# A change to a kernel

A Trainium2 kernel in raw Bass. Each change is traced through the code before it is run; then its result is given, and at the end why.

## The inputs

From the reference program:

~~~python
D_MODEL = 1024
BATCH = 1
SEQ = 128
DEPTH = 2
DEC_BATCH = 1
DEC_SEQ = 1024
PAST_LEN = 128
GRID_W = 64
EPS = 1e-6
N_BRANCH = 3
FN_WIDTH = D_MODEL // 4
FN_GROUPS = 4
POOL_WINDOWS = (2, 4, 8, 16)
POOL_WIDTH = D_MODEL // 4
POOL_GC = POOL_WIDTH // len(POOL_WINDOWS)
N_HEADS = 8
QK_NOPE = D_MODEL // 16
QK_ROPE = D_MODEL // 32
V_DIM = D_MODEL // 16
Q_RANK = D_MODEL // 4
KV_RANK = D_MODEL // 8
ATT_WIDTH = N_HEADS * V_DIM
ROPE_THETA = 10000.0
Q_BLOCK = 128
IN_SIZES = (FN_WIDTH, FN_WIDTH, POOL_WIDTH, POOL_WIDTH, Q_RANK, KV_RANK, QK_ROPE, ATT_WIDTH, N_BRANCH * D_MODEL)
IN_WIDTH = sum(IN_SIZES)
kernel_name = "hybrid_fourier_pool_mla_diffusion_step"
_drawn_inputs = setup_inputs
def setup_inputs(seed: int = 0) -> dict:
    key = jax.random.key(seed)
    ks = jax.random.split(key, 24)
    f32 = jnp.float32
    def nrm(k, shape, s):
        return jax.random.normal(k, shape, f32) * s
    return {
        'x_prompt': nrm(ks[0], (BATCH, SEQ, D_MODEL), 1.0),
        'x_sample': nrm(ks[1], (DEC_BATCH, DEC_SEQ, D_MODEL), 1.0),
        'cache_ckv': nrm(ks[2], (DEC_BATCH, DEPTH, PAST_LEN, KV_RANK), 1.0),
        'cache_krope': nrm(ks[3], (DEC_BATCH, DEPTH, PAST_LEN, QK_ROPE), 1.0),
        'c': nrm(ks[4], (DEC_BATCH, D_MODEL), 1.0),
        'c_ctx': nrm(ks[5], (D_MODEL,), 1.0),
        'norm_g': 1.0 + nrm(ks[6], (DEPTH, D_MODEL), 0.02),
        'w_mod': nrm(ks[7], (DEPTH, D_MODEL, 3 * D_MODEL), 0.5 * D_MODEL ** -0.5),
        'b_mod': nrm(ks[8], (DEPTH, 3 * D_MODEL), 0.01),
        'w_in': nrm(ks[9], (DEPTH, D_MODEL, IN_WIDTH), D_MODEL ** -0.5),
        'pool_w': nrm(ks[10], (DEPTH, len(POOL_WINDOWS), POOL_GC, POOL_GC), POOL_GC ** -0.5),
        'pool_scale': 1.0 + nrm(ks[11], (DEPTH, POOL_WIDTH), 0.02),
        'q_norm_g': 1.0 + nrm(ks[12], (DEPTH, Q_RANK), 0.02),
        'w_q_up': nrm(ks[13], (DEPTH, Q_RANK, N_HEADS * (QK_NOPE + QK_ROPE)), Q_RANK ** -0.5),
        'kv_norm_g': 1.0 + nrm(ks[14], (DEPTH, KV_RANK), 0.02),
        'w_kv_up': nrm(ks[15], (DEPTH, KV_RANK, N_HEADS * (QK_NOPE + V_DIM)), KV_RANK ** -0.5),
        'w_br_a': nrm(ks[16], (DEPTH, FN_WIDTH, D_MODEL), FN_WIDTH ** -0.5),
        'w_br_b': nrm(ks[17], (DEPTH, POOL_WIDTH, D_MODEL), POOL_WIDTH ** -0.5),
        'w_br_c': nrm(ks[18], (DEPTH, ATT_WIDTH, D_MODEL), ATT_WIDTH ** -0.5),
        'w_out': nrm(ks[19], (DEPTH, D_MODEL, D_MODEL), D_MODEL ** -0.5),
        'final_norm_g': 1.0 + nrm(ks[20], (D_MODEL,), 0.02),
    }
def setup_inputs(seed=0):
    import zlib
    import numpy as np
    out = dict(_drawn_inputs(seed))
    spreads = {}
    factors = {'cache_ckv': 8.0,
     'cache_krope': 8.0,
     'norm_g': 2.944,
     'b_mod': 3.979,
     'pool_scale': 8.0,
     'q_norm_g': 8.0,
     'w_q_up': 2.746,
     'kv_norm_g': 2.918,
     'final_norm_g': 2.947}
    for name, (base, spread) in spreads.items():
        noise = np.random.default_rng([zlib.crc32(name.encode()), seed]).standard_normal(out[name].shape)
        drawn = base * np.exp(spread * noise) if base else spread * noise
        out[name] = __import__('jax').numpy.asarray(drawn.astype(out[name].dtype))
    for name, factor in factors.items():
        out[name] = (out[name] * factor).astype(out[name].dtype)
    return out
~~~

## The kernel

This version passes the check below. Parts that the changes do not touch are left out, as marked.

~~~python
import numpy as np
from concourse import mybir
from concourse.alu_op_type import AluOpType as ALU
F32 = mybir.dt.float32
F32R = mybir.dt.float32r
ACT = mybir.ActivationFunctionType
AX = mybir.AxisListType
P = 128
D = 1024
DEPTH = 2
SEQ = 128
LAT = 1024
PAST = 128
TOK = LAT + SEQ
TT = TOK // P
KF = D // P
CH = 384
NCH = TOK // CH
CT = CH // P
HEADS = 8
NOPE, ROPE, VDIM = 64, 32, 64
QR, KVR = 256, 128
KEYS = LAT + PAST + SEQ
KS = KEYS // P
EPS = 1e-6
# ... lines 26 to 32 stand in the diff
SAMPLE0, PROMPT0, POOLW = PAD, PAD + LAT + 2 * PAD, LAT + SEQ + 4 * PAD
KVW = 224
def make_tables():
    n = np.arange(P)
    def cs(r, length, scale):
        ang = 2 * np.pi * ((n[:, None] * (8 * n[None, :] + r)) % length) / length if length == LAT \
# ... lines 39 to 61 left out
    half = ROPE // 2
    freqs = (10000.0 ** (-np.arange(0, half, 2, dtype=np.float32) / half)).astype(np.float32)
# ... lines 64 to 76 left out
    for g, w in enumerate(WINDOWS):
        rows = slice(64 * (g % 2), 64 * (g % 2) + 64)
        for e, (start, length) in enumerate(((0, LAT), (LAT - PAD, LAT), (0, SEQ), (SEQ - PAD, SEQ))):
# ... lines 80 to 85 left out
def bank_plan():
    phases = []
    def add(layer, name, first, banks, count):
        phases.append(((layer, name), first, banks, count))
    add(0, "vec", 6, 1, 1)
    add(0, "mod", 0, 6, 16)
# ... lines 92 to 98 stand in the diff
        add(l, "seq", 6, 2, 12)
        add(l, "chan", 0, 6, 6)
        add(l, "pool", 0, 6, 6)
        add(l, "attn", 6, 2, len(attention_items()))
        add(l, "score", 0, 5, HEADS * (3 * TT - 2))
        add(l, "mixed", 5, 1, HEADS * GROUPS)
# ... lines 105 to 131 left out
K_CHUNKS = ((0, 512), (512, 1024), (1024, 1280))
# ... lines 133 to 157 left out
VALUE_PARTS = ((0, 9), (9, 10))
# ... lines 159 to 178 left out
def attention_items():
# ... lines 180 to 184 left out
    return {key: n for n, key in enumerate(order)}
def hybrid_step(nc, x_prompt, x_sample, cache_ckv, cache_krope, c, c_ctx, norm_g, w_mod, b_mod, w_in,
# ... lines 187 to 190 left out
    class Region:
        def __init__(self, start, size):
            self.at, self.end = start, start + size
        def put(self, name, shape, dt=F32):
            t = nc.alloc_sbuf_tensor_at(name, [P] + shape, dt, offset=self.at)
            self.at += (4 * int(np.prod(shape)) + 31) // 32 * 32
            assert self.at <= self.end, name
            return t
# ... lines 199 to 205 stand in the diff
        return Region(*starts[name])
    const = Region(at, 229344 - at)
    ident = const.put("ident", [P])
    ones = const.put("ones", [P])
    q_scale = const.put("q_scale", [TOK])
    rope_at = const.at
    rope = const.put("rope", [2, 8, ROPE])
    rot_tmp = const.put("rot_tmp", [8, ROPE])
    r = Region(rope_at, 3072)
    rinvT = r.put("sum_inv_rows", [2, 2 * P])
    mixed_out = r.put("mixed_out", [2 * P])
    r = Region(rope_at, 3072)
# ... lines 218 to 226 left out
    ssq = const.put("ssq", [CT])
    root = const.put("root", [CT])
    rinv = const.put("rinv", [CT])
    lat_ssq = const.put("lat_ssq", [2 * TT])
# ... lines 231 to 235 left out
    rowsum = const.put("rowsum", [2])
    sum_inv = const.put("sum_inv", [2])
    qtmp_at = const.at
    qtmp = const.put("q_value", [2, CH])
    r = Region(qtmp_at, 1536)
    gq_rows = r.put("gq_rows", [QR])
# ... lines 242 to 247 stand in the diff
    XL = r.put("xn_low", [KF, TOK], F32R)
    r = region("xy")
    qhatT = r.put("qhatT", [2, TOK])
    V = r.put("values", [KS, HEADS * VDIM])
    kT = r.put("kT", [2, 2, KEYS], F32R)
    dft_at = r.at
    qT = r.put("qT", [2, 2, TOK], F32R)
    P0 = r.put("probs0", [TOK])
    r = Region(dft_at, starts["xy"][0] + SZ_XY - dft_at)
# ... lines 257 to 259 left out
    H = region("r2").put("rows", [TT, D])
    Y = region("r2").put("merged", [KF, TOK])
    r = region("r2")
    atok = r.put("fourier_in", [TT, 256])
    winA = Region(r.at, 4 * TT * QR).put("winA", [POOLW])
    qlat = r.put("qlat", [TT, QR])
    winB = Region(r.at, 4 * 9 * KVW).put("winB", [POOLW])
    kvk = r.put("kvk", [KS, KVW])
    binp = r.put("pool_in", [2, POOLW])
    r = region("r2")
    PT = r.put("probsT", [2, 2, 9, 2 * P], F32R)
    ws = region("ws").put("split_ws", [2, 2, KF, P], F32R)
    r = region("ws")
    dft_sd = r.put("dft_sd", [8, 256])
    U = r.put("dft_u", [8, 256])
    r = region("ws")
# ... lines 276 to 284 stand in the diff
    wkv = r.put("wkv", [HEADS * P])
    ckvT = r.put("ckvT", [KEYS])
    wq = r.put("wq_head", [2, 2, P])
    r = region("s")
    xhat = r.put("xhat", [CT, D])
    vtmp = r.put("xn_value", [3, CH])
    r = region("s")
# ... lines 292 to 294 left out
    diag = Region(qtmp_at, 4 * 2 * CH).put("diag", [4, P])
    r = region("ws")
    vec_rows = r.put("vec_rows", [P])
    mod_flat = r.put("mod_flat", [16, P])
    PS = nc.alloc_psum_tensor("ps", [P, 8, 512], F32)
    sems = {}
    def S(name):
        if name not in sems:
            sems[name] = nc.alloc_semaphore(name)
        return sems[name]
    bank_full = [S(f"bank_full{b}") for b in range(8)]
    bank_free = [S(f"bank_free{b}") for b in range(8)]
    raw_in = [S(f"raw_in{s}") for s in range(4)]
    SMALL = 16 * 13
    attn = attention_items()
    def item(l, phase, n):
        first, banks, start = plan[(l, phase)]
        return first + n % banks, start[n % banks] + n // banks
    def pe_takes(pe, l, phase, n):
        b, use = item(l, phase, n)
# ... lines 315 to 317 left out
    def filled(eng, l, phase, n):
        b, use = item(l, phase, n)
        eng.wait_ge(bank_full[b], use + 1)
        return b
    def read_out(eng, l, phase, n):
        b, use = item(l, phase, n)
        eng.wait_ge(bank_free[b], use + 1)
    units = []
    unit_at = {}
    def unit(key, srcs, split, release):
        unit_at[key] = len(units)
        units.append((srcs, split, release))
    n_split = 0
    split_plan = []
    last_in = {}
    def split_unit(key, srcs, dest, release):
        nonlocal n_split
        unit(key, srcs, n_split, None)
# ... lines 336 to 352 stand in the diff
            for n in (later(u) if l == 0 else ()):
                lm, m = LATER[n]
                unit(("later", n), [(0, KF, wcols(w_mod, lm, m * P))], None, (16 * (n + 1),))
# ... lines 356 to 368 stand in the diff
        h, j = divmod(m, TT)
        if j == 8:
            return PTp[:, part:part + 1, :]
        return PT[:, (j // 2) % 2, part, 3 * gg:3 * gg + 3, (j % 2) * P:(j % 2) * P + P]
    def pair_values(pair, k0, k1):
        return V[:, k0:k1, pair * P:(pair + 1) * P].rearrange("p k (h v) -> p k h v", h=2)
# ... lines 375 to 377 left out
    def arrived(eng, n):
        eng.wait_ge(raw_in[n % 4], arrived_at[n])
    def load_units(sp, lo, hi):
        for n in range(lo, hi):
            srcs = units[n][0]
            if n >= 4:
                _, k, release = units[n - 4]
                if k is not None:
                    sp.wait_ge(S("split_low"), k + 1)
                elif len(release) == 1:
                    sp.wait_ge(S("mod_sum"), release[0])
# ... lines 389 to 395 stand in the diff
    def rows_arrived(eng, ch, times):
        eng.wait_ge(S(f"rows_in{ch}"), 16 * CT * times)
    def low_done(eng, n):
        eng.wait_ge(S("xn_low_even"), (n + 1) // 2)
        if n // 2:
# ... lines 401 to 410 left out
    def _(sp):
        sp.dma_start(ident[:], tab["ident"]).then_inc(S("ident_in"), 16)
        for row, src in ((0, b_mod[0].rearrange("(r p) -> r p", p=P)), (24, b_mod[1].rearrange("(r p) -> r p", p=P)),
# ... lines 414 to 417 left out
            sp.dma_start(vec_rows[row:row + src.shape[0], :], src).then_inc(S("vec_in"), 16)
        xs = x_sample[0].rearrange("(t p) d -> p t d", p=P)
        def load_rows(t):
            sp.dma_start(H[:, t, :], xs[:, t, :] if t < 8 else x_prompt[0]).then_inc(S(f"rows_in{t // CT}"), 16)
        load_units(sp, 0, 6)
        for t in range(CT):
            load_rows(t)
            load_units(sp, 6 + 3 * t, 9 + 3 * t)
        load_units(sp, 15, unit_at[("tok", 0, 2)])
        for dst, src in ((q_scale, "q_scale"), (edge, "edge"), (pool_mat, "vec_zero")):
            sp.dma_start(dst[:], tab[src]).then_inc(S("const_in"), 16)
        for t in range(CT, 2 * CT):
            load_rows(t)
        load_units(sp, unit_at[("tok", 0, 2)], unit_at[("tok", 0, 4)])
        for t in range(2 * CT, TT):
            load_rows(t)
        for l in range(DEPTH):
            for ch in range(NCH):
                low_done(sp, KF * ((l * NCH) + ch + 1))
                sl = slice(ch * CH, (ch + 1) * CH)
                sp.dma_start(park_hi[:, :, sl], XH[:, :, sl].bitcast(F32)).then_inc(S("parked"), 16)
                sp.dma_start(park_lo[:, :, sl], XL[:, :, sl].bitcast(F32)).then_inc(S("parked"), 16)
                if ch == 0:
                    load_units(sp, unit_at[("tok", l, 4)], unit_at[("tok", l, 5)] + 1)
            sp.dma_start(gq_rows[:], q_norm_g[l:l + 1, :].broadcast_to([P, QR])).then_inc(S("small_in"), 16)
            sp.dma_start(gkv_rows[:], kv_norm_g[l:l + 1, :].broadcast_to([P, KVR])).then_inc(S("small_in"), 16)
# ... lines 444 to 446 left out
            sp.dma_start(kvk[:, 8, 0:KVR], cache_ckv[0, l]).then_inc(S("small_in"), 16)
            for off in (128, 160, 192):
                sp.dma_start(kvk[:, 8, off:off + ROPE], cache_krope[0, l]).then_inc(S("small_in"), 16)
# ... lines 450 to 456 left out
            load_units(sp, unit_at[("feat", l, 0)], unit_at[("feat", l, 9)] + 1)
            sp.wait_ge(S("lat_ready"), l + 1)
            sp.dma_start(new_ckv[0, l], kvk[:, 9, 0:KVR]).then_inc(S("stored"), 16)
            sp.dma_start(new_krope[0, l], kvk[:, 9, KVR:KVR + ROPE]).then_inc(S("stored"), 16)
            sp.wait_ge(S("parked"), 16 * 6 * (l + 1))
            filled(sp, l, "feat", 29)
# ... lines 463 to 468 left out
            def back(full, parked, k0, k1, name, ch=None):
                sl = slice(0, TOK) if ch is None else slice(ch * CH, (ch + 1) * CH)
                sp.dma_start(full[:, k0:k1, sl].bitcast(F32), parked[:, k0:k1, sl]).then_inc(S(name), 16)
            filled(sp, l, "score", (HEADS - 1) * (3 * TT - 2) - 1)
            sp.wait_ge(S("v_ready"), HEADS * (l + 1))
            back(XH, park_hi, 0, KF, "xn_back")
            back(XL, park_lo, 3, 4, "xn_back")
            filled(sp, l, "score", HEADS * (3 * TT - 2) - 1)
            back(XL, park_lo, 0, 3, "xn_back")
            back(XL, park_lo, 4, 6, "xn_back")
            filled(sp, l, "attn", attn[("t", TILES - 2, 2)])
            for ch in range(NCH):
                back(XL, park_lo, 6, KF, f"xn_back{ch}", ch)
# ... lines 482 to 489 left out
            for t in range(TT):
                if l == 0:
                    src = xs[:, t, :] if t < 8 else x_prompt[0]
                else:
                    src = rows_mid[:, t, :]
                sp.dma_start(H[:, t, :], src).then_inc(S(f"rows_in{t // CT}"), 16)
            if l + 1 == DEPTH:
                sp.dma_start(finalB[:], final_norm_g.rearrange("(a d) -> a d", a=1).broadcast_to([P, D])).then_inc(S("final_in"), 16)
            hi = unit_at[("tok", l + 1, 3)] + 1 if l + 1 < DEPTH else len(units)
            load_units(sp, unit_at[("out", l, 4)], hi)
            if l + 1 < DEPTH:
                for t in range(TT):
                    sp.wait_ge(S("rows_added"), 4 * TT * l + 3 * TT + t + 1)
                    sp.dma_start(rows_mid[:, t, :], H[:, t, :]).then_inc(S(f"mid_out{t // CT}"), 16)
# ... lines 504 to 510 left out
    @block.scalar
    def _(act):
        a = nc.scalar
        def split_high(key):
            k = split_k[key]
            n, dest, free_after = split_plan[k]
# ... lines 517 to 523 stand in the diff
                if l == 0:
                    rows_arrived(act, ch, 1)
                else:
                    act.wait_ge(S("rows_added"), 4 * TT * (l - 1) + 3 * TT + t + 1)
                a.activation(xhat[:, tt, :], H[:, t, :], ACT.Square, accum_out=ssq[:, tt:tt + 1])\
                    .then_inc(S("squares"), 1)
        def norm_roots(l, ch):
            if ch:
                filled(act, l, "norm", ch * KF - 1)
            squares(l, ch)
            act.wait_ge(S("mean_sq"), l * NCH + ch + 1)
            a.activation(root[:], ssq[:], ACT.Sqrt).then_inc(S("roots"), 1)
        def norm_values(l, ch, f0, f1):
            for f in range(f0, f1):
# ... lines 538 to 544 left out
                for i, (cond, c0, c1) in enumerate(parts):
                    ins = a.activation(vtmp[:, n % 3, c0:c1], PS[:, b, c0:c1], ACT.Identity,
# ... lines 547 to 549 left out
        read_out(act, 0, "vec", 0)
        for cond in range(2):
            a.activation(silu_c[:, :, cond], vecT[:, 68 + 8 * cond:76 + 8 * cond], ACT.Silu).then_inc(S("silu_c"), 1)
        norm_roots(0, 0)
        split_high(("tok", 0, 0))
        norm_values(0, 0, 0, 4)
        split_high(("tok", 0, 1))
# ... lines 557 to 592 stand in the diff
                    a.activation(lat_root[:], lat_ssq[:], ACT.Sqrt).then_inc(S("lat_root"), 1)
                if 1 <= u < 9:
                    split_high(("feat", l, u + 1))
                for ch in range(NCH):
                    b = filled(act, l, "feat", 3 * u + ch)
                    if u < 2:
                        if ch == 0:
                            act.wait_ge(S("pads"), l + 1)
                        for cond, c0, c1 in cond_parts(ch):
                            o = SAMPLE0 + ch * CH if cond == 0 else PROMPT0 - c0
                            ins = a.activation(binp[:, u, o + c0:o + c1], PS[:, b, c0:c1], ACT.Copy)
# ... lines 604 to 608 left out
            for n in range(6):
                b = filled(act, l, "turn", n)
                kt, ch = n // 3, n % 3
                a.activation(qhatT[:, kt, ch * CH:(ch + 1) * CH], PS[:, b, 0:CH], ACT.Copy).then_inc(bank_free[b], 1)
            for s in range(KS):
                b = filled(act, l, "val", s)
                a.activation(V[:, s, :], PS[:, b, :], ACT.Copy).then_inc(bank_free[b], 1)
            for n in range(12):
                b = filled(act, l, "seq", n)
                a.activation(XR[:, n % 2, :, n // 2, :], PS[:, b, 0:256].rearrange("p (c m) -> p c m", c=2),
                             ACT.Copy).then_inc(bank_free[b], 1)
# ... lines 620 to 630 left out
            def turned_high(m, gg):
# ... lines 632 to 642 left out
                ins = a.activation(turned_place(m, gg, 0), PS[:, b, 0:n * P].rearrange("p (k c) -> p k c", k=n), ACT.Copy)
                if gg == n - 1:
# ... lines 645 to 649 left out
                    ins = a.activation(sums_place(m), PS[:, b, CH:CH + P], ACT.Copy)
                ins.then_inc(S("pt_high"), 1)
            def lift(hh, gr):
# ... lines 653 to 659 left out
                a.activation(mixed_out[rows, 0:w], PS[lows, b, 0:w], ACT.Copy).then_inc(S("lifted"), 1)
            def beside_high(kind, h, i):
                if kind == "q":
                    sl = slice(i * CH, (i + 1) * CH)
                    read_out(act, l, "attn", attn[(kind, h, i)])
                    if h >= 2 and i == 0:
                        filled(act, l, "score", (h - 1) * (3 * TT - 2) - 1)
                    a.activation(qT[:, h % 2, 0, sl], qtmp[:, i % 2, :], ACT.Copy).then_inc(S("q_high"), 1)
                elif kind == "k":
                    b = filled(act, l, "attn", attn[(kind, h, i)])
                    c0, c1 = K_CHUNKS[i]
                    a.activation(kT[0:NOPE, h % 2, 0, c0:c1], PS[0:NOPE, b, 0:c1 - c0], ACT.Copy)\
                        .then_inc(S("k_high"), 1)
            def values_high(pair, part):
                k0, k1 = VALUE_PARTS[part]
                if pair:
                    filled(act, l, "mixed", 2 * pair * GROUPS - 2 + part)
                else:
                    for n in (KS - 2, KS - 1):
                        read_out(act, l, "val", n)
                    filled(act, l, "seq", 11)
                a.activation(vh[:, k0:k1, 0:4:3, :], pair_values(pair, k0, k1), ACT.Copy).then_inc(S("v_high"), 1)
# ... lines 682 to 704 left out
            split_high(("gate", l, 0))
            split_high(("gate", l, 1))
            def y_high(ch, j):
# ... lines 708 to 712 left out
                a.activation(XH[:, j, sl], Y[:, j, sl], ACT.Copy).then_inc(S("y_high"), 1)
            for n in range(24):
                for ch in range(NCH):
                    b = filled(act, l, "gate", 3 * n + ch)
                    if 3 * n + ch >= 3:
                        read_out(act, l, "branch", 3 * n + ch - 3)
                    a.activation(sig[:, ch, :], PS[:, b, 0:CH], ACT.Sigmoid).then_inc(bank_free[b], 1)
                    if n == 23:
                        if ch == 0:
                            filled(act, l, "branch", 68)
                            split_high(("out", l, 0))
                            split_high(("out", l, 1))
                        for j in range(KF - 1):
                            y_high(ch, j)
                if n + 2 < 24:
                    split_high(("gate", l, n + 2))
# ... lines 729 to 731 left out
            for u in (2, 3):
                split_high(("out", l, u))
            for u in range(4, 8):
                split_high(("out", l, u))
            if l + 1 < DEPTH:
                split_high(("tok", l + 1, 0))
                split_high(("tok", l + 1, 1))
                norm_roots(l + 1, 0)
                norm_values(l + 1, 0, 0, KF)
            else:
                for ch in range(NCH):
                    act.wait_ge(S("roots"), DEPTH * NCH + ch)
                    squares(DEPTH, ch)
                    act.wait_ge(S("mean_sq"), DEPTH * NCH + ch + 1)
                    a.activation(root[:], ssq[:], ACT.Sqrt).then_inc(S("roots"), 1)
    @block.gpsimd
    def _(pool):
        g = nc.gpsimd
        def split_low(key):
            k = split_k[key]
# ... lines 752 to 758 stand in the diff
                pool.wait_ge(S("xn_high"), n + 1)
                sl = slice(ch * CH, (ch + 1) * CH)
                g.tensor_tensor(XL[:, f, sl], vtmp[:, (ch * KF + f) % 3, :], XH[:, f, sl].bitcast(F32),
                                ALU.subtract).then_inc(S("xn_low_even"), 1)
        g.memset(ones[:], 1.0).then_inc(S("ones"), 1)
        split_low(("tok", 0, 0))
        norm_low(0, 0, 0, 4)
        split_low(("tok", 0, 1))
# ... lines 767 to 775 stand in the diff
            for i, (o, w) in enumerate(((0, PAD), (SAMPLE0 + LAT, 2 * PAD), (PROMPT0 + SEQ, PAD))):
                ins = g.memset(binp[:, :, o:o + w], 0.0)
            ins.then_inc(S("pads"), 1)
            for u in range(2, 10):
                split_low(("feat", l, u))
            filled(pool, l, "turn", 13)
            for kt in range(2):
                read_out(pool, l, "feat", 3 * kt + 2)
# ... lines 784 to 803 left out
            def values_low(pair, part):
# ... lines 805 to 807 left out
                k0, k1 = VALUE_PARTS[part]
                g.tensor_tensor(vh[:, k0:k1, 1:3, :], pair_values(pair, k0, k1), vh[:, k0:k1, 0:4:3, :].bitcast(F32),
                                ALU.subtract).then_inc(S("v_ready"), 1)
            def q_low(h, i):
# ... lines 812 to 815 left out
                g.tensor_tensor(qT[:, h % 2, 1, sl], qtmp[:, i % 2, :], qT[:, h % 2, 0, sl].bitcast(F32), ALU.subtract)\
                    .then_inc(S("q_low"), 1)
            def gated(hh, gr):
# ... lines 819 to 827 left out
                g.tensor_tensor(x, sums, x, ALU.mult).then_inc(S("scaled"), 1)
                pool.wait_ge(S("scaled"), l * HEADS * GROUPS + G + 1)
                read_out(pool, l, "mixed", G)
                g.tensor_tensor(x, mixed_out[rows, 0:w], x, ALU.mult).then_inc(S("gated"), 1)
            read_out(pool, l, "feat", 29)
# ... lines 833 to 847 left out
            split_low(("gate", l, 0))
            split_low(("gate", l, 1))
            for j in range(KF):
                for b in range(3):
                    if 3 * j + b == 23:
                        split_low(("out", l, 0))
                        split_low(("out", l, 1))
                        for ch in range(NCH):
                            for jj in range(0, KF, 2):
                                sl = slice(ch * CH, (ch + 1) * CH)
                                pool.wait_ge(S("y_high"), l * NCH * KF + Y_PIECES.index((ch, jj)) + 1)
                                g.tensor_tensor(XL[:, jj, sl], Y[:, jj, sl], XH[:, jj, sl].bitcast(F32), ALU.subtract)\
                                    .then_inc(S("y_low_even"), 1)
                    if b:
                        for ch in range(NCH):
                            q = 6 * j + (b - 1) * 3 + ch
                            sl = slice(ch * CH, (ch + 1) * CH)
                            read_out(pool, l, "branch", (3 * j + b) * 3 + ch)
                            if b == 1:
                                read_out(pool, l, "branch", 3 * j * 3 + ch)
# ... lines 868 to 874 left out
            for u in (2, 3):
                split_low(("out", l, u))
            for p in range(4):
                for t in range(TT):
                    n = p * TT + t
                    if l + 1 < DEPTH and p == 3 and t in (1, 2):
                        split_low(("tok", l + 1, t - 1))
                    if t == 5 and p in (0, 1):
                        split_low(("out", l, 4 + 2 * p))
                        split_low(("out", l, 5 + 2 * p))
                    read_out(pool, l, "out", n)
                    if p == 0:
                        rows_arrived(pool, t // CT, l + 2)
                    dst = H[:, t, p * 256:(p + 1) * 256]
                    g.tensor_tensor(dst, dst, tmpw[:, n % 2, :], ALU.add).then_inc(S("rows_added"), 1)
                    if l + 1 < DEPTH and p == 3 and t in NORM_IN_OUT:
                        norm_low(l + 1, *NORM_IN_OUT[t])
    @block.vector
    def _(dve):
        v = nc.vector
        def norm_scale(l, ch, final=False):
            gch = l * NCH + ch
            dve.wait_ge(S("squares"), CT * (gch + 1))
            v.tensor_scalar(ssq[:], ssq[:], 1.0 / D, EPS, ALU.mult, ALU.add).then_inc(S("mean_sq"), 1)
# ... lines 899 to 903 left out
            for tt in range(CT):
                t = ch * CT + tt
                if final:
                    v.scalar_tensor_tensor(H[:, t, :], H[:, t, :], rinv[:, tt:tt + 1], finalB[:], ALU.mult,
                                           ALU.mult).then_inc(S("y_rows"), 1)
                else:
                    v.tensor_scalar(xhat[:, tt, :], H[:, t, :], rinv[:, tt:tt + 1], None, ALU.mult)\
                        .then_inc(S("xhat"), 1)
        def norm_dve(l, ch, f0=0, f1=KF):
            for f in range(f0, f1):
                n = ch * KF + f
                read_out(dve, l, "norm", n)
                if l and f == 0:
                    filled(dve, l - 1, "out", 3 * TT + ch * CT + CT - 1)
                sl = slice(ch * CH, (ch + 1) * CH)
                v.tensor_copy(XH[:, f, sl], vtmp[:, n % 3, :]).then_inc(S("xn_high"), 1)
                if f % 2:
                    dve.wait_ge(S("xn_high"), l * NCH * KF + n + 1)
                    v.tensor_tensor(XL[:, f, sl], vtmp[:, n % 3, :], XH[:, f, sl].bitcast(F32), ALU.subtract)\
                        .then_inc(S("xn_low_odd"), 1)
        def later_modulation(n):
# ... lines 925 to 930 left out
            read_out(dve, 0, *later_item(n))
            v.tensor_tensor(modT[:, l % 2, m, :], mod_pair[:], vecT[:, 24 * l + m:24 * l + m + 1].broadcast_to([P, 2]),
                            ALU.add).then_inc(S("mod_ready"), 1)
        def mod_products(n):
            nu = unit_at[("later", n)]
            arrived(dve, nu)
            for k in range(KF):
                for cond in range(2):
                    acc = mod_sums[:, n % 2, cond, :]
                    w = raw[:, nu % 4, k, :]
                    if k == 0:
                        v.tensor_scalar(acc, w, silu_c[:, k, cond:cond + 1], None, ALU.mult).then_inc(S("mod_sum"), 1)
                    else:
                        dve.wait_ge(S("mod_sum"), 16 * n + 2 * k + cond - 1)
                        v.scalar_tensor_tensor(acc, w, silu_c[:, k, cond:cond + 1], acc, ALU.mult, ALU.add)\
                            .then_inc(S("mod_sum"), 1)
        def scales(l):
            for cond in range(2):
                ins = v.scalar_tensor_tensor(scaleT[:, :, cond], modT[:, l % 2, 8:16, cond], 1.0,
                                             vecT[:, 48 + 8 * l:56 + 8 * l], ALU.add, ALU.mult)
# ... lines 951 to 953 left out
        read_out(dve, 0, "vec", 0)
# ... lines 955 to 962 left out
        read_out(dve, 0, "modt", 0)
        scales(0)
        norm_dve(0, 0)
        for l in range(DEPTH):
            for ch in (1, 2):
                norm_scale(l, ch)
                norm_dve(l, ch)
            dve.wait_ge(S("small_in"), SMALL * (l + 1))
# ... lines 971 to 987 stand in the diff
            kr = kvk[:, 0:8, KVR:KVR + ROPE]
            kr1 = kvk[:, 0:8, KVR + ROPE:KVR + 2 * ROPE]
            for hf in range(2):
                for a2 in range(2):
                    o = 16 * a2 + 8 * hf
                    oo = 16 * a2 + 8 * (1 - hf)
                    v.tensor_tensor(rot_tmp[:, :, o:o + 8], kr[:, :, oo:oo + 8], rope[:, 1, :, o:o + 8], ALU.mult)\
                        .then_inc(S("rope_rot"), 1)
            v.tensor_tensor(kr1, kr, rope[:, 0], ALU.mult).then_inc(S("rope_rot"), 1)
            dve.wait_ge(S("rope_rot"), 6 * l + 5)
            v.tensor_tensor(kr1, kr1, rot_tmp[:], ALU.add).then_inc(S("rope_rot"), 1)
            dve.wait_ge(S("rope_rot"), 6 * l + 6)
            v.tensor_copy(kvk[:, 0:8, KVR + 2 * ROPE:KVW], kr1)
            for o in (160, 192):
                v.tensor_copy(kvk[:, 9, o:o + ROPE], kvk[:, 9, KVR:KVR + ROPE])
# ... lines 1003 to 1005 left out
            for t in range(TT):
                v.scalar_tensor_tensor(qlat[:, t, :], qlat[:, t, :], lat_rinv[:, t:t + 1], gq_rows[:], ALU.mult, ALU.mult)
            for t in range(TT):
                s = t if t < 8 else 9
                ins = v.scalar_tensor_tensor(kvk[:, s, 0:KVR], kvk[:, s, 0:KVR], lat_rinv[:, TT + t:TT + t + 1],
                                             gkv_rows[:], ALU.mult, ALU.mult)
            ins.then_inc(S("lat_ready"), 1)
            filled(dve, l, "feat", 29)
# ... lines 1014 to 1019 left out
            half = 0.5 ** 0.5
            v.tensor_tensor(ss, atok[:, 0:4, :], atok[:, 4:8, :], ALU.add).then_inc(S("dft8"), 1)
            v.tensor_tensor(dd, atok[:, 0:4, :], atok[:, 4:8, :], ALU.subtract).then_inc(S("dft8"), 1)
            dve.wait_ge(S("dft8"), 8 * l + 2)
            v.tensor_tensor(atok[:, 0:2, :], ss[:, 0:2], ss[:, 2:4], ALU.add).then_inc(S("dft8"), 1)
            v.tensor_tensor(U[:, 4], ss[:, 0], ss[:, 2], ALU.subtract)
            v.tensor_tensor(U[:, 5], ss[:, 3], ss[:, 1], ALU.subtract)
            v.tensor_tensor(atok[:, 2], dd[:, 1], dd[:, 3], ALU.subtract).then_inc(S("dft8"), 1)
# ... lines 1028 to 1030 left out
            v.tensor_tensor(U[:, 1], atok[:, 0], atok[:, 1], ALU.subtract)
            v.scalar_tensor_tensor(U[:, 2], atok[:, 2], half, dd[:, 0], ALU.mult, ALU.add)
            v.scalar_tensor_tensor(U[:, 6], atok[:, 2], -half, dd[:, 0], ALU.mult, ALU.add).then_inc(S("dft8"), 1)
            v.scalar_tensor_tensor(U[:, 3], atok[:, 3], -half, dd[:, 2], ALU.mult, ALU.subtract).then_inc(S("dft8"), 1)
            v.scalar_tensor_tensor(U[:, 7], atok[:, 3], -half, dd[:, 2], ALU.mult, ALU.add).then_inc(S("dft8"), 1)
            for n in range(4):
# ... lines 1037 to 1042 left out
                for u in range(2):
                    ins = v.tensor_tensor(kT[NOPE:, u, 1, sl], PS[NOPE:, b, 0:w], kT[NOPE:, u, 0, sl].bitcast(F32),
                                          ALU.subtract)
                ins.then_inc(bank_free[b], 1)
            def head_weights(h):
# ... lines 1048 to 1050 left out
                c0 = h * (NOPE + ROPE)
                v.tensor_copy(wq[:, u, :, 0:96], wq_raw[:, :, c0:c0 + 96])
                for a2 in range(2):
                    for hf in range(2):
                        dst = wq[:, u, :, 96 + 16 * a2 + 8 * hf:104 + 16 * a2 + 8 * hf]
                        so = c0 + NOPE + 16 * a2 + 8 * (1 - hf)
                        ins = v.tensor_scalar(dst, wq_raw[:, :, so:so + 8], 1.0 if hf else -1.0, None, ALU.mult)
                ins.then_inc(S("wq_ready"), 1)
            def beside_dve(kind, h, i):
                b = filled(dve, l, "attn", attn[(kind, h, i)])
                if kind == "q":
# ... lines 1062 to 1065 left out
                    v.tensor_tensor(qtmp[:, i % 2, :], PS[:, b, 0:CH], q_scale[:, sl], ALU.mult).then_inc(bank_free[b], 1)
                elif kind == "k":
                    c0, c1 = K_CHUNKS[i]
                    dve.wait_ge(S("k_high"), (l * HEADS + h) * 3 + i + 1)
                    v.tensor_tensor(kT[0:NOPE, h % 2, 1, c0:c1], PS[0:NOPE, b, 0:c1 - c0],
                                    kT[0:NOPE, h % 2, 0, c0:c1].bitcast(F32), ALU.subtract).then_inc(bank_free[b], 1)
            def pool_edges(kt):
                dve.wait_ge(S("window"), 6 * l + (2 if kt == 0 else 6))
                for hf, wn in ((0, winA), (1, winB)):
                    rows = slice(64 * hf, 64 * hf + 64)
                    for e, o in enumerate((SAMPLE0, SAMPLE0 + LAT - PAD, PROMPT0, PROMPT0 + SEQ - PAD)):
                        ins = v.tensor_tensor(wn[rows, o:o + PAD], wn[rows, o:o + PAD], edge[rows, kt, e, :], ALU.mult)
                    ins.then_inc(S("edges"), 1)
                dve.wait_ge(S("edges"), 4 * l + 2 * kt + 2)
                for hf, wn in ((0, winA), (1, winB)):
                    rows = slice(64 * hf, 64 * hf + 64)
                    x = binp[rows, kt, PAD:POOLW - PAD]
                    v.scalar_tensor_tensor(x, wn[rows, PAD:POOLW - PAD], 1.0 / WINDOWS[2 * kt + hf], x, ALU.mult,
                                           ALU.subtract).then_inc(S("pooled"), 1)
# ... lines 1085 to 1124 left out
            def turned_low(m, gg):
# ... lines 1126 to 1128 left out
                v.tensor_tensor(turned_place(m, gg, 1), PS[:, b, 0:n * P].rearrange("p (k c) -> p k c", k=n),
                                turned_place(m, gg, 0).bitcast(F32), ALU.subtract).then_inc(bank_free[b], 1)
# ... lines 1131 to 1183 left out
            for j in range(KF):
                for b3 in range(3):
# ... lines 1186 to 1201 left out
                    for ch in range(NCH):
                        n = u * 3 + ch
                        read_out(dve, l, "gate", n)
# ... lines 1205 to 1213 left out
                        v.tensor_tensor(dst, PS[:, b, 0:CH], sig[:, ch, :], ALU.mult).then_inc(bank_free[b], 1)
# ... lines 1215 to 1222 left out
            for n in range(4):
                read_out(dve, l, "gbc", n)
            for p in range(4):
                for t in range(TT):
                    n = p * TT + t
                    b = filled(dve, l, "out", n)
                    if n >= 2:
                        dve.wait_ge(S("rows_added"), 4 * TT * l + n - 1)
                    v.tensor_tensor(tmpw[:, n % 2, :], PS[:, b, 0:256], gateB[:, int(t == 8), p * 256:(p + 1) * 256],
                                    ALU.mult).then_inc(bank_free[b], 1)
# ... lines 1233 to 1247 left out
    def _(pe):
        mm = nc.tensor.matmul
        def three_pass(out, wh, wl, xh, xl, first, last):
            mm(out, wh, xh, start=first, stop=False)
            mm(out, wh, xl, start=False, stop=False)
            return mm(out, wl, xh, start=False, stop=last)
        def mod_item(m):
# ... lines 1255 to 1257 left out
            for k in range(KF):
                ins = mm(PS[0:2, b, 0:P], silu_c[:, k, :], raw[:, nu % 4, k, :], start=(k == 0), stop=(k == KF - 1))
# ... lines 1260 to 1266 left out
        def norm_turn(l, ch, f0, f1):
            if f0 == 0:
                pe.wait_ge(S("xhat"), 9 * l + CT * (ch + 1))
            for f in range(f0, f1):
                b = pe_takes(pe, l, "norm", ch * KF + f)
                for tt in range(CT):
                    ins = nc.tensor.transpose(PS[:, b, tt * P:(tt + 1) * P], xhat[:, tt, f * P:(f + 1) * P], ident[:])
# ... lines 1274 to 1279 left out
        for m in range(16):
            mod_item(m)
        for m in range(10, 16):
            read_out(pe, 0, "mod", m)
        for m in range(16):
            ins = nc.tensor.transpose(PS[:, 6, 2 * m:2 * m + 2], mod_flat[0:2, m, :], ident[0:2, 0:2])
# ... lines 1286 to 1305 stand in the diff
                sl = slice(ch * CH, (ch + 1) * CH)
                for k in range(KF):
                    ins = three_pass(PS[:, b, 0:CH], ws[:, u % 2, 0, k, :], ws[:, u % 2, 1, k, :], XH[:, k, sl],
                                     XL[:, k, sl], k == 0, k == KF - 1)
                ins.then_inc(bank_full[b], 1)
            for u in range(10):
                pe.wait_ge(S("split_low"), split_k[("feat", l, u)] + 1)
                for ch in range(NCH):
                    columns("feat", l, u, ch, 3 * u + ch)
            pe.wait_ge(S("lat_ready"), l + 1)
            for n in range(6):
                kt, ch = n // 3, n % 3
                b = pe_takes(pe, l, "turn", n)
                for tt in range(CT):
                    ins = nc.tensor.transpose(PS[:, b, tt * P:(tt + 1) * P], qlat[:, ch * CT + tt, kt * P:(kt + 1) * P], ident[:])
                ins.then_inc(bank_full[b], 1)
            for kind in range(2):
                for n in range(4):
                    b = pe_takes(pe, l, "turn", 6 + 4 * kind + n)
                    for s in range(3 * n, min(3 * n + 3, KS)):
                        src = kvk[:, s, 0:P] if kind == 0 else kvk[:, s, KVW - P:KVW]
                        ins = nc.tensor.transpose(PS[:, b, (s - 3 * n) * P:(s - 3 * n + 1) * P], src, ident[:])
                    ins.then_inc(bank_full[b], 1)
            for n in range(4):
                read_out(pe, l, "turn", 6 + n)
# ... lines 1331 to 1336 left out
            for n in range(12):
# ... lines 1338 to 1343 left out
                elif r == 5:
# ... lines 1345 to 1349 left out
            for n in range(10, 12):
                read_out(pe, l, "seq", n)
            cd, sd, nsd = chan_dft[:, 0, :], chan_dft[:, 1, :], chan_dft[:, 2, :]
            for n in range(6):
# ... lines 1354 to 1358 left out
                elif part == 1:
# ... lines 1360 to 1367 left out
            def beside_pe(kind, h, i):
# ... lines 1369 to 1376 left out
                else:
                    c0, c1 = K_CHUNKS[i]
                    ins = mm(PS[0:NOPE, b, 0:c1 - c0], wkv[:, h * P:h * P + NOPE], ckvT[:, c0:c1], start=True, stop=True)
                ins.then_inc(bank_full[b], 1)
            def scores(m, c):
                h, j = divmod(m, TT)
                if j == 0 and c == 0:
                    pe.wait_ge(S("q_low"), (l * HEADS + h + 1) * 3)
                    for i in range(3):
                        read_out(pe, l, "attn", attn[("k", h, i)])
# ... lines 1387 to 1390 left out
                three_pass(PS[:, b, 0:P if j == 8 else CH], qT[:, u, 0, qs], qT[:, u, 1, qs], kT[:, u, 0, ks],
                           kT[:, u, 1, ks], True, True).then_inc(bank_full[b], 1)
            def turn(m, gg):
                read_out(pe, l, "score", score_item(m, gg))
# ... lines 1395 to 1455 left out
            for j in range(KF):
                for b3 in range(3):
                    u = 3 * j + b3
                    pe.wait_ge(S("split_low"), split_k[("gate", l, u)] + 1)
# ... lines 1460 to 1472 left out
                    k0, k1 = ((0, 2), (2, 4), (4, 8))[b3]
# ... lines 1474 to 1481 left out
            for p in range(4):
                pe.wait_ge(S("split_low"), split_k[("out", l, 2 * p + 1)] + 1)
# ... lines 1484 to 1524 left out
~~~

## The check

Each version is built for the chip and then run in the instruction-level simulator with its race detector on. The run must end, and the outputs must be finite and agree with the reference within bounds. A version can fail by a data race, a semaphore race, a deadlock, NaN or inf, wrong values, a read of memory that it has not written, or a refusal by the build. The simulator fills memory that was never written with NaN and refuses most reads of bytes that still belong to an earlier tile.

## Change 1, to the kernel above

~~~diff
--- before.py
+++ after.py
@@ -26,7 +26,8 @@
 GRID_W = 64
 WINDOWS = (2, 4, 8, 16)
 COL_AIN, COL_AZ, COL_BIN, COL_BZ, COL_Q, COL_KV, COL_CZ, COL_G = 0, 256, 512, 768, 1024, 1280, 1440, 1952
-TOK_COLS = (COL_AIN, COL_Q, COL_CZ - 256)
+LATENT = QR + KVR + 32
+TOK_UNITS = tuple((COL_AIN + P * i, P) for i in range(2)) + tuple((COL_Q + P * i, min(P, LATENT - P * i)) for i in range(4))
 FEAT_COLS = tuple(COL_BIN + P * i for i in range(2)) + tuple(COL_AZ + P * i for i in range(2)) \
     + tuple(COL_BZ + P * i for i in range(2)) + tuple(COL_CZ + P * i for i in range(4))
 PAD = 8
@@ -92,7 +93,7 @@
     add(0, "modt", 6, 1, 1)
     add(0, "norm", 6, 2, NCH * KF)
     for l in range(DEPTH):
-        add(l, "tok", 0, 3, 3 * TT)
+        add(l, "tok", 0, 3, 2 * TT)
         add(l, "feat", 0, 6, 3 * len(FEAT_COLS))
         add(l, "turn", 0, 6, 14)
         add(l, "val", 6, 2, KS)
@@ -199,7 +200,7 @@
     SZ_BR, SZ_RAW, SZ_XY, SZ_R2, SZ_WS, SZ_S = 36864, 16384, 73728, 36864, 16384, 17408
     at = base
     starts = {}
-    for name, size in (("br", SZ_BR), ("raw", SZ_RAW), ("xy", SZ_XY), ("r2", SZ_R2), ("ws", SZ_WS), ("s", SZ_S)):
+    for name, size in (("br", SZ_BR), ("ws", SZ_WS), ("raw", SZ_RAW), ("xy", SZ_XY), ("r2", SZ_R2), ("s", SZ_S)):
         starts[name] = (at, size)
         at += size
     def region(name):
@@ -242,6 +243,9 @@
     gkv_rows = r.put("gkv_rows", [KVR])
     BR = region("br").put("branch", [KF, TOK])
     bs = region("br").put("split_br", [4, 2, KF, P], F32R)
+    half = starts["br"][0] + 4 * 2 * 2 * KF * P
+    wlat = Region(half, SZ_BR + SZ_WS).put("split_latent", [2, KF, LATENT], F32R)
+    wlat_end = half + 4 * 2 * KF * LATENT
     raw = region("raw").put("raw", [4, KF, P])
     r = region("xy")
     XH = r.put("xn_high", [KF, TOK], F32R)
@@ -276,9 +280,9 @@
     P1 = r.put("probs1", [TOK])
     vh = r.put("head_values", [KS, 4, VDIM], F32R)
     PTp = r.put("probsT_prompt", [2, P], F32R)
-    r = region("ws")
+    finalB = region("ws").put("final_rows", [D])
+    r = Region(wlat_end, starts["ws"][0] + SZ_WS - wlat_end)
     gateB = r.put("gate_rows", [2, D])
-    finalB = r.put("final_rows", [D])
     tmpw = r.put("tmpw", [2, 256])
     r = region("s")
     wq_raw = r.put("wq_raw", [2, HEADS * (NOPE + ROPE)])
@@ -336,17 +340,17 @@
         split_plan.append((unit_at[key], dest, last_in.get(dest)))
         last_in[dest] = release
         n_split += 1
-    def wcols(w, l, c0):
-        return w[l].rearrange("(k p) n -> p k n", p=P)[:, :, c0:c0 + P]
+    def wcols(w, l, c0, width=P):
+        return w[l].rearrange("(k p) n -> p k n", p=P)[:, :, c0:c0 + width]
     for m in range(16):
         unit(("mod", 0, m), [(0, KF, wcols(w_mod, 0, m * P))], None, (0, "mod", m))
     for l in range(DEPTH):
-        for p in range(3):
-            for u in range(2):
-                split_unit(("tok", l, 2 * p + u), [(0, KF, wcols(w_in, l, TOK_COLS[p] + u * P))],
-                           2 + 2 * (p % 2) + u, (l, "tok", p * TT + TT - 1))
+        for u, (c0, width) in enumerate(TOK_UNITS):
+            split_unit(("tok", l, u), [(0, KF, wcols(w_in, l, c0, width))], 2 + u if u < 2 else 4 + u,
+                       (l, "tok", (TT if u < 2 else 2 * TT) - 1))
+        last_in[0] = (l, "tok", 2 * TT - 1)
         for u, c0 in enumerate(FEAT_COLS):
-            split_unit(("feat", l, u), [(0, KF, wcols(w_in, l, c0))], u % 2, (l, "feat", 3 * u + 2))
+            split_unit(("feat", l, u), [(0, KF, wcols(w_in, l, c0))], 2 + u if u < 2 else u % 2, (l, "feat", 3 * u + 2))
         for u in range(3 * KF):
             split_unit(("gate", l, u), [(0, KF, wcols(w_in, l, COL_G + (u % 3) * D + (u // 3) * P))],
                        u % 2, (l, "gate", 3 * u + 2))
@@ -356,13 +360,19 @@
         for u in range(8):
             split_unit(("out", l, u), [(0, KF, wcols(w_out, l, u * P))], 2 + u % 4,
                        (l, "out", (u // 2) * TT + TT - 1))
+        for d in range(6, 10):
+            last_in[d] = (l, "out", 4 * TT - 1)
     arrivals = [0] * 4
     arrived_at = []
     for n, (srcs, _, _) in enumerate(units):
         arrivals[n % 4] += 16 * len(srcs)
         arrived_at.append(arrivals[n % 4])
     def split_dest(d):
+        if d >= 6:
+            return wlat[:, :, :, P * (d - 6):min(P * (d - 5), LATENT)]
         return ws[:, d] if d < 2 else bs[:, d - 2]
+    def raw_unit(n):
+        return raw[:, n % 4, :, 0:units[n][0][0][2].shape[-1]]
     split_no = {u: k for k, (u, _, _) in enumerate(split_plan)}
     split_k = {key: split_no[n] for key, n in unit_at.items() if n in split_no}
     def turned_place(m, gg, part):
@@ -389,7 +399,7 @@
                 else:
                     filled(sp, *release)
             for k0, k1, src in srcs:
-                sp.dma_start(raw[:, n % 4, k0:k1, :], src).then_inc(raw_in[n % 4], 16)
+                sp.dma_start(raw_unit(n)[:, k0:k1, :], src).then_inc(raw_in[n % 4], 16)
     def load_branch(sp, l, j):
         for k0, k1, src in ((0, 2, w_br_a), (2, 4, w_br_b), (4, 8, w_br_c)):
             sp.dma_start(wbr[:, j % 2, k0:k1, :], wcols(src, l, j * P)).then_inc(S(f"branch_in{j % 2}"), 16)
@@ -517,7 +527,7 @@
             arrived(act, n)
             if free_after:
                 filled(act, *free_after)
-            a.activation(split_dest(dest)[:, 0], raw[:, n % 4], ACT.Copy).then_inc(S("split_high"), 1)
+            a.activation(split_dest(dest)[:, 0], raw_unit(n), ACT.Copy).then_inc(S("split_high"), 1)
         def squares(l, ch):
             for tt in range(CT):
                 t = ch * CT + tt
@@ -557,36 +567,33 @@
         norm_values(0, 0, 4, KF)
         for l in range(DEPTH):
             norm_roots(l, 1)
-            for p in range(3):
+            for p in range(2):
                 for t in range(TT):
                     b = filled(act, l, "tok", p * TT + t)
                     if t == 0:
-                        act.wait_ge(S("xhat"), 9 * l + 3 * (p + 1))
+                        act.wait_ge(S("xhat"), 9 * l + (9 if p else 3))
                         if l:
-                            act.wait_ge(S(f"mid_out{p}"), 16 * CT)
+                            for ch in ((1, 2) if p else (0,)):
+                                act.wait_ge(S(f"mid_out{ch}"), 16 * CT)
                     if p == 0:
                         ins = a.activation(atok[:, t, :], PS[:, b, 0:256], ACT.Copy)
-                    elif p == 1:
-                        ins = a.activation(qlat[:, t, :], PS[:, b, 0:256], ACT.Copy)
                     else:
                         s = t if t < 8 else 9
-                        ins = a.activation(kvk[:, s, 0:160], PS[:, b, 96:256], ACT.Copy)
+                        a.activation(qlat[:, t, :], PS[:, b, 0:QR], ACT.Copy)
+                        ins = a.activation(kvk[:, s, 0:LATENT - QR], PS[:, b, QR:LATENT], ACT.Copy)
                     ins.then_inc(bank_free[b], 1)
                     if p == 0 and t + 1 in NORM_IN_ROWS:
                         norm_values(l, NORM_IN_ROWS[t + 1], 0, KF)
                     if p == 0 and t == 2:
                         norm_roots(l, 2)
-                    if p == 0 and t == 5:
-                        for u in (2, 3):
+                    if p == 0 and t in (2, 5):
+                        for u in ((2, 3) if t == 2 else (4, 5)):
                             split_high(("tok", l, u))
-                    if p == 1 and t == 0:
-                        for u in (4, 5):
-                            split_high(("tok", l, u))
-                if p == 1:
-                    if l:
-                        act.wait_ge(S("rows_added"), 4 * TT * l)
+                if p == 0:
                     split_high(("feat", l, 0))
                     split_high(("feat", l, 1))
+            if l:
+                act.wait_ge(S("rows_added"), 4 * TT * l)
             for u in range(10):
                 if u == 1:
                     act.wait_ge(S("lat_mean"), l + 1)
@@ -752,7 +759,7 @@
             n, dest, _ = split_plan[k]
             pool.wait_ge(S("split_high"), k + 1)
             d = split_dest(dest)
-            g.tensor_tensor(d[:, 1], raw[:, n % 4], d[:, 0].bitcast(F32), ALU.subtract).then_inc(S("split_low"), 1)
+            g.tensor_tensor(d[:, 1], raw_unit(n), d[:, 0].bitcast(F32), ALU.subtract).then_inc(S("split_low"), 1)
         def norm_low(l, ch, f0=0, f1=KF):
             for f in range(f0 + f0 % 2, f1, 2):
                 n = l * NCH * KF + ch * KF + f
@@ -767,9 +774,8 @@
         norm_low(0, 0, 4, KF)
         for l in range(DEPTH):
             for u in range(2, 6):
-                if u == 2:
-                    norm_low(l, 1)
-                    norm_low(l, 2)
+                if u % 2 == 0:
+                    norm_low(l, u // 2)
                 split_low(("tok", l, u))
             split_low(("feat", l, 0))
             split_low(("feat", l, 1))
@@ -971,17 +977,15 @@
             if l == 0:
                 dve.wait_ge(S("const_in"), 48)
             for t in range(TT):
+                s = t if t < 8 else 9
                 read_out(dve, l, "tok", TT + t)
-                v.tensor_tensor_reduce(rot_tmp[:].rearrange("p a b -> p (a b)"), qlat[:, t, :], qlat[:, t, :], 1.0, 0.0, ALU.mult, ALU.add,
+                squares = rot_tmp[:].rearrange("p a b -> p (a b)")
+                v.tensor_tensor_reduce(squares, qlat[:, t, :], qlat[:, t, :], 1.0, 0.0, ALU.mult, ALU.add,
                                        lat_ssq[:, t:t + 1]).then_inc(S("lat_ssq"), 1)
-                dve.wait_ge(S("lat_ssq"), 18 * l + t + 1)
-            for t in range(TT):
-                s = t if t < 8 else 9
-                read_out(dve, l, "tok", 2 * TT + t)
-                v.tensor_tensor_reduce(rot_tmp[:].rearrange("p a b -> p (a b)")[:, 0:KVR], kvk[:, s, 0:KVR],
-                                       kvk[:, s, 0:KVR], 1.0, 0.0, ALU.mult, ALU.add,
-                                       lat_ssq[:, TT + t:TT + t + 1]).then_inc(S("lat_ssq"), 1)
-                dve.wait_ge(S("lat_ssq"), 18 * l + TT + t + 1)
+                dve.wait_ge(S("lat_ssq"), 18 * l + 2 * t + 1)
+                v.tensor_tensor_reduce(squares[:, 0:KVR], kvk[:, s, 0:KVR], kvk[:, s, 0:KVR], 1.0, 0.0, ALU.mult,
+                                       ALU.add, lat_ssq[:, TT + t:TT + t + 1]).then_inc(S("lat_ssq"), 1)
+                dve.wait_ge(S("lat_ssq"), 18 * l + 2 * t + 2)
             v.tensor_scalar(lat_ssq[:, 0:TT], lat_ssq[:, 0:TT], 1.0 / QR, EPS, ALU.mult, ALU.add)
             v.tensor_scalar(lat_ssq[:, TT:2 * TT], lat_ssq[:, TT:2 * TT], 1.0 / KVR, EPS, ALU.mult, ALU.add)\
                 .then_inc(S("lat_mean"), 1)
@@ -1286,20 +1290,19 @@
         ins.then_inc(bank_full[6], 1)
         norm_turn(0, 0, 0, KF)
         for l in range(DEPTH):
-            for p in range(3):
-                pe.wait_ge(S("split_low"), split_k[("tok", l, 2 * p + 1)] + 1)
-                w = bs[:, 2 * (p % 2):2 * (p % 2) + 2]
+            for p in range(2):
+                pe.wait_ge(S("split_low"), split_k[("tok", l, 5 if p else 1)] + 1)
                 for t in range(TT):
                     if p == 0 and t % CT == 0:
                         low_done(pe, KF * (l * NCH + t // CT + 1))
                     b = pe_takes(pe, l, "tok", p * TT + t)
                     sl = slice(t * P, (t + 1) * P)
-                    out = PS[:, b, 0:256]
+                    out = PS[:, b, 0:LATENT if p else 256]
                     for k in range(KF):
+                        wh, wl = (wlat[:, i, k, :] if p else bs[:, 0:2, i, k, :] for i in range(2))
                         if p == 0 and t in NORM_IN_ROWS:
                             norm_turn(l, NORM_IN_ROWS[t], k, k + 1)
-                        ins = three_pass(out, XH[:, k, sl], XL[:, k, sl], w[:, :, 0, k, :], w[:, :, 1, k, :],
-                                         k == 0, k == KF - 1)
+                        ins = three_pass(out, XH[:, k, sl], XL[:, k, sl], wh, wl, k == 0, k == KF - 1)
                     ins.then_inc(bank_full[b], 1)
             def columns(phase, l, u, ch, n):
                 b = pe_takes(pe, l, phase, n)
~~~

### Trace

1. The hunks, in order.
 - `TOK_COLS` becomes `TOK_UNITS`, six (column, width) pairs, the last 32 wide; `LATENT` = 416.
 - `bank_plan`: "tok" takes 18 items on banks 0-2 instead of 27.
 - Regions: "ws" now follows "br". New `wlat` [2, 8, 416] starts 16384 bytes into "br".
 - `finalB` moves to the start of "ws"; `gateB` and `tmpw` start at `wlat_end`.
 - Split plan: tok units go to dests 2, 3, 6-9; feat units 0, 1 go to dests 2, 3. `last_in` gets entries for 0 and 6-9. `split_dest` and `raw_unit` are added or extended.
 - SP load, ACT split and Pool split use `raw_unit`.
 - ACT: two tok passes, splits at t = 2 and 5, `rows_added` wait moved.
 - Pool: `norm_low` interleaved with the splits.
 - DVE: the two sums of squares share a loop.
 - PE: two passes, pass 1 reading `wlat`.

2. Columns. `TOK_UNITS` gives (0,128), (128,128), (1024,128), (1152,128), (1280,128), (1408,32), ending at 1440 = `COL_CZ`. Dests for u = 2..5 are 6..9; dest 9 is `wlat[:, :, :, 384:416]`, width 32, matching `raw_unit`. Pass 1 output is 416 fp32 columns, under the 512 of one PSUM bank that the Trainium skill's PSUM page allows per matmul. ACT copies 0:256 to `qlat` and 256:416 to `kvk[:, s, 0:160]`. All sizes agree.

3. Layout. `half` = br + 4·2·2·8·128 = br + 16384, just past `bs[:, 0:2]`. `wlat` is 4·2·8·416 = 26624 bytes, ending at br + 43008, that is ws + 6144. It covers `bs[:, 2:4]`, the br tail, and ws bytes 0 to 6144. `gateB` takes ws 6144-14336 and `tmpw` 14336-16384: an exact fit, and the assertion `self.at <= self.end` holds. The total does not grow.

4. Does `wlat` overwrite something live? At layer 0, `vec_rows` (ws 0-512) and `mod_flat` (512-8704) share its low half. PE transposes them before its tok loop, ACT splits ("tok",0,2) only after `filled(act, l, "tok", ...)` for t = 2, and Pool follows `split_high`. Closed by PE's program order. At layer 1, `last_in[d] = (l, "out", 4 * TT - 1)` holds dests 6-9 until the out matmuls have read `bs[:, 2:4]`.

5. Does the new `gateB` place collide with gate weights? It now reaches ws[1], which holds gate unit 23. The lines that write `gateB` are left out. PE cannot start the out products' operands before the gates, and ACT passes `filled(act, l, "gate", 71)` before the omitted lines after its gate loop. At layer 1, feat 2 and 3 rewrite ws only after `act.wait_ge(S("rows_added"), 4 * TT * l)`, so `gateB` and `tmpw` are dead. No fault is visible here.

6. Split order. `split_plan` runs tok 2, 3, 4, 5, feat 0, 1. ACT issues 2, 3 at t = 2, then 4, 5 at t = 5, then feat 0, 1; Pool goes `norm_low(l, 1)`, 2, 3, `norm_low(l, 2)`, 4, 5, feat 0, 1. Would Pool stall on chunk 2 while ACT needs tok 4? `NORM_IN_ROWS` is left out, but chunk 2 must be normed after `norm_roots(l, 2)` at t = 2 and before PE's `low_done` at t = 6, so ACT's order matches Pool's. Raw slots: tok 4 (n = 20) needs unit 16 split, tok 5 needs unit 17; both were split before the loop. No cycle.

7. r2 overlaps. In pass 1 ACT writes `qlat` (9216-18432) and `kvk` (18432-27392) over `H` rows 2 to 6, which belong to chunks 0, 1 and 2. It waits for xhat 9l+9 and, at layer 1, `mid_out1` and `mid_out2`; `mid_out0` was waited for in pass 0. Good.

8. DVE sums. `lat_ssq` counts 18l+2t+1 and 18l+2t+2, reaching 18(l+1); `squares` has 256 elements and each write of it follows a wait on the one before. `read_out(dve, l, "tok", TT + t)` covers both ACT copies, since only the second increments and the PSUM page makes ScalarE strict FIFO. Local `squares` and `half` shadow nothing used in the DVE block.

9. PE pass loop. The generator gives `wlat[:, 0, k, :]` and `wlat[:, 1, k, :]` for p = 1, and `bs[:, 0:2, i, k, :]` for p = 0, matching dests 2 and 3. The wait on `split_k[("tok", l, 5)]` covers all of `wlat`.

10. Feat units. Producer: `split_unit(("feat", l, u), ..., 2 + u if u < 2 else u % 2, ...)`, so units 0 and 1 are written to dests 2 and 3, and `split_dest` returns `bs[:, 0]` and `bs[:, 1]`. Who reads them? `columns("feat", l, u, ch, 3 * u + ch)` is called for u = 0..9, and its printed body, which the diff leaves alone, is `three_pass(PS[:, b, 0:CH], ws[:, u % 2, 0, k, :], ws[:, u % 2, 1, k, :], XH[:, k, sl], ...`. The diff stops at `b = pe_takes(...)`. So units 0 and 1 still read ws[0] and ws[1], where nothing put their weights.

11. What lies there at layer 0? For u = 0, ws[0] is bytes 0-8192: 0-6144 is the tail of `wlat`'s low half, and 6144-8192 lies in `mod_flat`, used as `mod_flat[0:2, m, :]`. For u = 1, ws[1] is 8192-16384; `mod_flat` ends at 8704, so 8704-16384 has had no writer. Could feat 3, dest 1, have been split there already? ACT splits feat u+1 at loop step u, so feat 3 comes at u = 2, after `filled` for feat items 3-5. `gateB`, `tmpw`, `U`, `vh` and `P1` come later still. The bytes are unwritten, hence NaN.

12. Is it a race first? Feat 2 overwrites ws[0] at ACT step u = 1, after `filled` of feat items 0-2, so PE's reads for u = 0 are finished. Feat 3 follows items 3-5 likewise. The wrong reads are ordered with every write seen.

13. Consequence. NaN stationary weights make PSUM NaN for feat items 3-5. ACT copies those into `binp[:, 1, ...]`, which feeds the pool branch.

14. Ranking. Steps 2 to 9 show no fault. Step 10 is certain on every schedule and is met early in layer 0: PE multiplies ws bytes never filled, and NaN appears in PSUM and `binp`. The underlying act is a read of unwritten bytes, but in this raw kernel it should surface as NaN on the way. Finite wrong values would need every ws byte written. The forecast is NaN, with the unwritten-read class as the nearest alternative.

Verdict before the run: it produces NaN or inf (chance of passing: 3 in 100).

### Result

The version read memory that it had not written, or went out of bounds.

~~~text
RuntimeError: Attempt to read data for sbuf tensor split_ws_102 (id: 59) accessed memory that's potentially conflicting with
  - split_latent_81 (line 196, 
~~~

## Trying a fix

Step 10 found it: `columns` reads ws for feat units 0 and 1. The refused tensor `split_ws_102` (id 59) is that operand; `split_latent_81`, named with line 196 before the message is cut, is `wlat` over ws[0]. Only the read must follow dests 2 and 3.

~~~diff
--- before.py
+++ after.py
@@ -1309,5 +1309,6 @@
                 sl = slice(ch * CH, (ch + 1) * CH)
                 for k in range(KF):
-                    ins = three_pass(PS[:, b, 0:CH], ws[:, u % 2, 0, k, :], ws[:, u % 2, 1, k, :], XH[:, k, sl],
+                    w = bs if phase == "feat" and u < 2 else ws
+                    ins = three_pass(PS[:, b, 0:CH], w[:, u % 2, 0, k, :], w[:, u % 2, 1, k, :], XH[:, k, sl],
                                      XL[:, k, sl], k == 0, k == KF - 1)
                 ins.then_inc(bank_full[b], 1)
~~~

Feat units 0 and 1 now read `bs[:, 0]` and `bs[:, 1]`, which `split_dest` gives for dests 2 and 3, and PE waits for `split_low` first. Later feat units and the gate phase keep ws. No count or space total changes. The remaining risk is a left-out SP wait that needs pass 1 before feat unit 0 loads, or a left-out write to `BR` before PE finishes unit 1; both look unlikely. Chance of passing: 88 in 100.

The patched version failed with a data race.

~~~text
RaceCondition: Single-core race (core 0)
WRITE(gate_rows_109) without proper synchronization with prior op READ(split_ws_102) which is PE instruction #5333, but this WRITE is only synchronized with PE instructions through #5331.
Prior Instruction I-19836 :  PE Matmult out=[dt.float32@ps_set+1024:[[4096, 128], [1, 384]]] in=[dt.float32r@xn_low_84_set+768:[[9216, 128], [1, 384]], dt.float32r@split_ws_102_set+2048:[[4096, 128], [1, 128]]] start_tensor_calc=False stop_tensor_calc=False tile_size=(128, 128) tile_position=(0, 0) 
Current Instruction I-10189 : DVE TensorCopy wait:S[bank_full7]>=162 out=[dt.float32@gate_rows_109_set+512:[[2048, 128], [1, 512]]] in=[dt.float32@ps_set+3584:[[4096, 128], [1, 512]]]  update:S[bank_free7]++1
~~~

### A second try, on top of the first

The first fault is gone; the race it hid now shows. The DVE copy writes `gate_rows_109` +512, the second half of row 0. With `gateB` at `wlat_end` (ws byte 6144), that write starts at byte 8192, exactly ws[1]. PE #5333 reads `split_ws_102` +2048, ws[1], k = 0, with `XH`'s low partner at +768, chunk 2; likely it is gate unit 23. The copy is ordered only after PE #5331. Step 5 missed this: the old `gateB` lay in ws[0] alone. The change's move of `gateB` is at fault, so the old order `gateB`, `finalB`, `tmpw` returns. `wlat` may share `gateB`'s bytes: at layer 1, ACT's `norm_roots(l, 2)` waits for every `rows_added` before splitting tok 2.

~~~diff
--- before.py
+++ after.py
@@ -246,5 +246,4 @@
     half = starts["br"][0] + 4 * 2 * 2 * KF * P
     wlat = Region(half, SZ_BR + SZ_WS).put("split_latent", [2, KF, LATENT], F32R)
-    wlat_end = half + 4 * 2 * KF * LATENT
     raw = region("raw").put("raw", [4, KF, P])
     r = region("xy")
@@ -281,7 +280,7 @@
     vh = r.put("head_values", [KS, 4, VDIM], F32R)
     PTp = r.put("probsT_prompt", [2, P], F32R)
-    finalB = region("ws").put("final_rows", [D])
-    r = Region(wlat_end, starts["ws"][0] + SZ_WS - wlat_end)
+    r = region("ws")
     gateB = r.put("gate_rows", [2, D])
+    finalB = r.put("final_rows", [D])
     tmpw = r.put("tmpw", [2, 256])
     r = region("s")
~~~

`gateB` takes ws 0-8192, `finalB` 8192-12288 and `tmpw` 12288-14336, the places relative to ws that passed before change 1, and the gate schedule is unchanged. The new overlap is `wlat` on `gateB` up to byte 6144. All `rows_added` counts follow DVE's reads of `gateB`, and ACT passes them before the first `wlat` split at layer 1. A further hidden race in left-out lines remains possible. Chance of passing: 87 in 100.

The patched version passed the check.

The patch cures both faults: the pass confirms the redirected read and the restored `gateB` place together (the patched version was not run on a chip). The first hunk of the last patch only removes `wlat_end`, a name that its second hunk leaves unused. Given up is the change's separate place for `gateB`: it now shares bytes with `wlat` and leans on ACT's `rows_added` wait. The first try's "The remaining risk is" named two left-out guesses, but the risk that struck was `gateB` over ws[1]. That the race's reader is gate unit 23 rests on left-out lines.

## Why change 1 failed

Two rules decide the case, both from the code. A read must use the bytes that its producer wrote: before the change, feature units 0 and 1 went to dests 0 and 1, so `ws[:, u % 2]` in `columns` agreed with the split plan.

A buffer may be written over a weight slot only behind that slot's last reader. Before the change `gateB` lay in ws[0] and `finalB` and `tmpw` in ws[1], so the copies into `gateB` had to follow only the readers of ws[0]. The move carried `gateB` into ws[1] and brought no wait for its readers.

`gateB` need not avoid `wlat`, since both are ordered by waits already there.

A chip would be harmed by the first fault: the code has it multiply by latent weights and stale bytes (not run). Nothing found by the race detector orders the second fault's write behind the read, so there the result would depend on timing.

The trace in hindsight. The outcome forecast, NaN on the way, did not occur, but the cause was right. Step 10 decided it: the destinations moved and `columns` did not. Step 11 correctly recounted that ws 0-6144 holds the tail of `wlat`.

Step 14 is false in "NaN appears in PSUM and `binp`" and in "it should surface as NaN on the way": the simulator refused the read itself. Also false there is "a read of unwritten bytes" for the first access: those bytes were written, by `split_latent`. The matmuls of step 13 for u = 1 were not reached.

Step 14 is also wrong in "Steps 2 to 9 show no fault". Step 5 saw that the new `gateB` reaches ws[1], then cleared it with ACT's wait on gate item 71. The write that raced is a copy by DVE, which that wait does not hold back. Step 6 rests on the unprinted `NORM_IN_ROWS`; the patched version ran to the end, so its claim of no cycle stands.

To carry over. When a change moves a producer's destination slot, trace every consumer that recomputes the slot from the loop index instead of the plan. If the old slot now overlaps another tensor, check first for a refused read of that tensor's bytes before expecting NaN. When a buffer moves onto another slot, find the engine that writes the buffer and the wait that puts it behind that slot's last reader; a wait on a different engine counts only if the writing engine in turn waits, directly or through other engines, for something done after that wait.
